# A change to a kernel

A Trainium2 kernel in raw Bass. Each change is traced through the code before it is run; then its result is given, and at the end why.

## The inputs

From the reference program:

~~~python
D_MODEL = 1024
BATCH = 1
SEQ = 2048
DEPTH = 1
CHUNK = 64
N_MEM = 256
ROPE_THETA = 10000.0
EPS = 1e-6
NEG = -1e30
SWA_HEADS = 8
SWA_KV_HEADS = 2
SWA_GROUP = SWA_HEADS // SWA_KV_HEADS
SWA_HEAD_DIM = 64
SWA_WINDOW = 128
SWA_WIN_CHUNKS = SWA_WINDOW // CHUNK
MLA_HEADS = 4
MLA_Q_RANK = 192
MLA_KV_RANK = 128
MLA_NOPE_DIM = 64
MLA_ROPE_DIM = 32
MLA_QK_DIM = MLA_NOPE_DIM + MLA_ROPE_DIM
MLA_V_DIM = 64
MLA_QBLOCK = 128
MEM_HEADS = 4
MEM_HEAD_DIM = 64
COL_SWA_Q = SWA_HEADS * SWA_HEAD_DIM
COL_SWA_K = SWA_KV_HEADS * SWA_HEAD_DIM
COL_SWA_V = SWA_KV_HEADS * SWA_HEAD_DIM
COL_MLA_Q = MLA_Q_RANK
COL_MLA_KV = MLA_KV_RANK
COL_MLA_KR = MLA_ROPE_DIM
COL_MEM_Q = MEM_HEADS * MEM_HEAD_DIM
COL_SIZES = (COL_SWA_Q, COL_SWA_K, COL_SWA_V, COL_MLA_Q, COL_MLA_KV, COL_MLA_KR, COL_MEM_Q)
D_IN = sum(COL_SIZES)
SPLIT_POINTS = tuple(int(v) for v in np.cumsum(COL_SIZES)[:-1])
D_FF = 4 * D_MODEL
kernel_name = "hybrid_swa_mla_memxattn_block"
def setup_inputs(seed: int = 0) -> dict:
    key = jax.random.key(seed)
    ks = jax.random.split(key, 24)
    f32 = jnp.float32
    def w(k, shape, fan_in):
        return jax.random.normal(k, shape, f32) * (fan_in ** -0.5)
    def gain(k, shape):
        return 1.0 + 0.02 * jax.random.normal(k, shape, f32)
    L = DEPTH
    return {
        "x": jax.random.normal(ks[0], (BATCH, SEQ, D_MODEL), f32),
        "mem": jax.random.normal(ks[1], (BATCH, N_MEM, D_MODEL), f32),
        "g_attn": gain(ks[2], (L, D_MODEL)),
        "w_in": w(ks[3], (L, D_MODEL, D_IN), D_MODEL),
        "swa_q_norm": gain(ks[4], (L, SWA_HEAD_DIM)),
        "swa_k_norm": gain(ks[5], (L, SWA_HEAD_DIM)),
        "swa_sinks": 0.5 * jax.random.normal(ks[6], (L, SWA_HEADS), f32),
        "mla_q_a_norm": gain(ks[7], (L, MLA_Q_RANK)),
        "mla_w_uq": w(ks[8], (L, MLA_Q_RANK, MLA_HEADS * MLA_QK_DIM), MLA_Q_RANK),
        "mla_kv_a_norm": gain(ks[9], (L, MLA_KV_RANK)),
        "mla_w_ukv": w(ks[10], (L, MLA_KV_RANK, MLA_HEADS * (MLA_NOPE_DIM + MLA_V_DIM)), MLA_KV_RANK),
        "mla_q_norm": gain(ks[11], (L, MLA_QK_DIM)),
        "mla_k_norm": gain(ks[12], (L, MLA_QK_DIM)),
        "mem_norm": gain(ks[13], (L, D_MODEL)),
        "mem_w_kv": w(ks[14], (L, D_MODEL, 2 * MEM_HEADS * MEM_HEAD_DIM), D_MODEL),
        "mem_q_norm": gain(ks[15], (L, MEM_HEAD_DIM)),
        "mem_k_norm": gain(ks[16], (L, MEM_HEAD_DIM)),
        "w_o": w(ks[17], (L, MIX_WIDTH, D_MODEL), MIX_WIDTH),
        "g_ffn": gain(ks[18], (L, D_MODEL)),
        "w_ff1": w(ks[19], (L, D_MODEL, D_FF), D_MODEL),
        "w_ff2": w(ks[20], (L, D_FF, D_MODEL), D_FF),
    }
def setup_inputs(seed=0):
    import zlib
    import numpy as np
    out = dict(_drawn_inputs(seed))
    spreads = {}
    factors = {'g_attn': 8.0,
     'swa_q_norm': 8.0,
     'swa_k_norm': 8.0,
     'swa_sinks': 8.0,
     'mla_q_a_norm': 8.0,
     'mla_kv_a_norm': 8.0,
     'mla_q_norm': 8.0,
     'mla_k_norm': 8.0,
     'mem_norm': 8.0,
     'mem_q_norm': 8.0,
     'mem_k_norm': 8.0,
     'g_ffn': 9.482}
    for name, (base, spread) in spreads.items():
        noise = np.random.default_rng([zlib.crc32(name.encode()), seed]).standard_normal(out[name].shape)
        drawn = base * np.exp(spread * noise) if base else spread * noise
        out[name] = __import__('jax').numpy.asarray(drawn.astype(out[name].dtype))
    for name, factor in factors.items():
        out[name] = (out[name] * factor).astype(out[name].dtype)
    return out
~~~

## The kernel

This version passes the check below. Parts that the changes do not touch are left out, as marked.

~~~python
from contextlib import ExitStack
import numpy as np
import concourse.bass as bass
from concourse import mybir
ALU = mybir.AluOpType
ACT = mybir.ActivationFunctionType
AX = mybir.AxisListType
F32 = mybir.dt.float32
F32R = mybir.dt.float32r
P = 128
SEQ, DM, FF = 2048, 1024, 4096
NMEM = 256
KD = DM // P
# ... lines 14 to 19 left out
LH, LQR, LKR, LN, LR, LV = 4, 192, 128, 64, 32, 64
LD = LN + LR
MH, MD = 4, 64
# ... lines 23 to 27 left out
C_MQ = C_KR + LR
DIN = C_MQ + MH * MD
CUTS = [(0, C_K), (C_K, C_KVA), (C_KVA, DIN)]
HP = SH // 2
VW = 66
# ... lines 33 to 45 left out
def tile_at(i, c):
    return Tile(n=2 * i + c, pair=i + c // 2, b=c % 2, r=None, reg=not isinstance(i, int))
# ... lines 48 to 52 left out
def wait(eng, sem, value, alone=True):
    if not isinstance(value, int) or value > 0:
        eng.wait_ge(sem, value)
    if alone and not isinstance(value, int) and eng.engine in ALONE:
        eng.sem_inc(ALONE[eng.engine], 1)
class Chain:
    def __init__(self, eng, sem, n, per_tile):
        self.eng, self.sem, self.n, self.per, self.k = eng, sem, n, per_tile, 0
# ... lines 61 to 67 left out
        wait(self.eng, self.sem, self.n * self.per + self.k)
    def end(self):
        assert self.k == self.per, (self.k, self.per)
def make_identity(pool, ident, sem):
    pool.memset(ident[:, :], 0.0).then_inc(sem, 1)
# ... lines 73 to 79 stand in the diff
        def ps(name, shape):
            return c.enter_context(nc.psum_tensor("m_" + name, shape, F32))
        def sem(name):
            return ctx.enter_context(nc.semaphore("m_" + name))
        NMT = NMEM // P
        KVW = 2 * MH * MD
        mem_at = nc.sbuf_base
        mem_x = sb("mem_x", [P, NMT, DM])
        g_row = sb("g_row", [P, DM])
        k_gain = sb("k_gain", [P, 2, MD])
        g_col = sb("g_col", [P, KD])
        junk = sb("junk", [P, DM], mybir.dt.bfloat16)
        sq = [sb(f"sq{b}", [P, MH * MD]) for b in range(NMT)]
        stat = [sb(f"stat{b}", [P, 8]) for b in range(NMT)]
# ... lines 94 to 114 stand in the diff
        g_col_loaded = sem("g_col_loaded")
        w_lo_done = sem("w_lo_done")
        mw_hi_done = sem("mw_hi_done")
        mw_lo_done = sem("mw_lo_done")
        act = sem("act_steps")
# ... lines 120 to 126 stand in the diff
        with nc.Block() as block:
# ... lines 128 to 135 stand in the diff
                sp.dma_start(k_gain[:, 1, :], A["mem_q_norm"][0:1, :].broadcast_to([P, MD])).then_inc(mem_loaded, 16)
                with nc.allow_non_contiguous_dma(reason="one gain per feature"):
                    sp.dma_start(g_col[:, :], A["g_attn"][0].rearrange("(k p) -> p k", p=P)).then_inc(g_col_loaded, 16)
# ... lines 139 to 154 stand in the diff
                pool.memset(half[:, :], -0.5).then_inc(ident_made, 1)
                pool.wait_ge(ident_made, 3)
                for k, cols, width, sums, n in ((1, slice(0, 1), DM, act, 1), (3, slice(4, 8), MD, dve_s, 3)):
                    for b in range(NMT):
                        pool.wait_ge(sums, step(n, b))
                        pool.tensor_scalar(stat[b][:, cols], stat[b][:, cols], 1.0 / width, EPS, ALU.mult, ALU.add).then_inc(pool_s, 1)
                    for b in range(NMT):
                        pool.wait_ge(pool_s, step(k, b))
                        pool.tensor_tensor(stat[b][:, cols], stat[b][:, cols], half[:, 0:cols.stop - cols.start], ALU.pow).then_inc(pool_s, 1)
# ... lines 164 to 171 stand in the diff
                        ac.wait_ge(act, step(1, b - 1))
                    ac.activation(junk[:, :], mem_x[:, b, :], ACT.Square, accum_out=stat[b][:, 0:1]).then_inc(act, 1)
                ac.wait_ge(mw_loaded, 16)
                for k in range(KD):
                    ac.activation(mw_hi[:, k, :], mw_raw[:, k, :], ACT.Copy).then_inc(mw_hi_done, 1)
                for b in range(NMT):
# ... lines 178 to 184 stand in the diff
                    ac.activation(kv[:, b, :], pM[b][:, :], ACT.Copy).then_inc(act, 1)
                for b in range(NMT):
                    ac.wait_ge(act, step(3, b))
# ... lines 188 to 195 stand in the diff
            @block.vector
            def _(dve):
# ... lines 198 to 204 stand in the diff
                for b in range(NMT):
                    dve.wait_ge(pool_s, step(2, b))
                    dve.scalar_tensor_tensor(out=xn[b][:, :], in0=mem_x[:, b, :], scalar=stat[b][:, 0:1],
                                             in1=g_row[:, :], op0=ALU.mult, op1=ALU.mult).then_inc(dve_s, 1)
                for k in range(KD):
                    dve.wait_ge(mw_hi_done, k + 1)
                    dve.tensor_tensor(mw_lo[:, k, :], mw_raw[:, k, :], mw_hi[:, k, :].bitcast(F32), ALU.subtract).then_inc(mw_lo_done, 1)
                for b in range(NMT):
# ... lines 213 to 220 stand in the diff
                for b in range(NMT):
                    dve.wait_ge(pool_s, step(4, b))
                    dve.tensor_tensor(kn[b][:, :, :], kv[:, b, 0:MH * MD].rearrange("p (h d) -> p h d", d=MD),
                                      stat[b][:, 4:8].rearrange("p (h a) -> p h a", a=1).broadcast_to([P, MH, MD]), ALU.mult).then_inc(dve_s, 1)
                dve.wait_ge(gain_made, 1)
                for b in range(NMT):
                    dve.wait_ge(dve_s, step(4, b))
                    dve.tensor_tensor(kn[b][:, :, :], kn[b][:, :, :],
                                      k_gain[:, 0, :].rearrange("p (a d) -> p a d", a=1).broadcast_to([P, MH, MD]), ALU.mult).then_inc(dve_s, 1)
                v = kv[:, :, MH * MD:].rearrange("p b (h d) -> p h b d", d=MD)
                for e in range(2):
# ... lines 232 to 239 stand in the diff
                                      ALU.subtract).then_inc(k_lo_done, 1)
            @block.tensor
            def _(pe):
                pe.wait_ge(ident_made, 2)
                for b in range(NMT):
                    pe.wait_ge(dve_s, step(1, b))
                    for k in range(KD):
                        ins = pe.transpose(pX[b][:, k, :], xn[b][:, k * P:(k + 1) * P], ident[:, :])
                    ins.then_inc(pe_s, 1)
                pe.wait_ge(mw_lo_done, KD)
                for b in range(NMT):
                    pe.wait_ge(dve_s, step(2, b))
                    products(pe, pM[b][:, :], [(xT_hi[b][:, k, :], xT_lo[b][:, k, :], mw_hi[:, k, :], mw_lo[:, k, :])
                                               for k in range(KD)]).then_inc(pe_s, 1)
                for b in range(NMT):
                    pe.wait_ge(dve_s, step(5, b))
                    for h in range(MH):
                        ins = pe.transpose(pT[b][:, h, :], kn[b][:, h, :], ident[:, :])
                    ins.then_inc(pe_s, 1)
def products(pe, out, parts, st=None, first=True, last=True):
    n = len(parts) * 3
    j = 0
    for l_hi, l_lo, r_hi, r_lo in parts:
        for a, b in ((l_hi, r_hi), (l_hi, r_lo), (l_lo, r_hi)):
            ins = pe.matmul(out, a, b, start=(first and j == 0), stop=(last and j == n - 1))
            j += 1
    if st is not None:
        st.add(ins)
    return ins
def over_heads(ap, n):
# ... lines 270 to 276 stand in the diff
    B_PE, R_PE, C_PE, D_PE = 3, 3, 2, 2
    N_ACT, N_POOL, N_DVE = 6, 3, 12
    H_ACT, H_DVE = 4, 4
    L_ACT, L_POOL, L_DVE = 4, 3, 10
    W_DVE, V_POOL = 6, 4
    sems = []
    with ExitStack() as c:
        def sb(name, shape, dt=F32):
            return c.enter_context(nc.sbuf_tensor("p_" + name, shape, dt))
        def ps(name, shape):
            return c.enter_context(nc.psum_tensor("p_" + name, shape, F32))
# ... lines 288 to 294 stand in the diff
        g_lat = sb("g_lat", [P, 2, LD])
        g_up = sb("g_up", [P, 3])
        uq_hi = sb("uq_hi", [P, 2, LH * LD], F32R)
        uq_lo = sb("uq_lo", [P, 2, LH * LD], F32R)
        ukv_hi = sb("ukv_hi", [P, LH * (LN + LV)], F32R)
        ukv_lo = sb("ukv_lo", [P, LH * (LN + LV)], F32R)
        consts = sb("consts", [P, 32])
        junk = sb("junk", [P, DM], mybir.dt.bfloat16)
# ... lines 303 to 306 left out
        stat_l = sb("stat_l", [P, 2, LH])
        xT_hi = [sb(f"xT_hi{b}", [P, KD, P], F32R) for b in range(2)]
        xT_lo = [sb(f"xT_lo{b}", [P, KD, P], F32R) for b in range(2)]
        proj = sb("proj", [P, DIN])
        sq = sb("sq", [P, DIN])
# ... lines 312 to 317 left out
        lq = sb("lq", [P, LH, LD])
        lkv = sb("lkv", [P, LH, LN + LV])
        sq_lq = sb("sq_lq", [P, LH, LD])
# ... lines 321 to 326 left out
        lv = sb("lv", [P, LH, 2, VW], F32R)
# ... lines 328 to 339 left out
        p_lo = sb("p_lo", [P, 2, SH * CHUNK], F32R)
        mo = [sb(f"mo{b}", [P, HP, P]) for b in range(2)]
        pP = [ps(f"pP{j}", [P, 512]) for j in range(2)]
        pG = ps("pG", [P, 1024])
        pB = ps("pB", [P, 512])
# ... lines 345 to 351 stand in the diff
        up_hi, up_lo = sem("up_hi"), sem("up_lo")
        const_made, first_tops = sem("const_made"), sem("first_tops")
        x_squared, x_rms = sem("x_squared"), sem("x_rms")
        x_turned, x_hi_done, x_lo_done = sem("x_turned"), sem("x_hi_done"), sem("x_lo_done")
        projected = sem("projected")
# ... lines 357 to 368 left out
        m_stored, lv_stored = sem("m_stored"), sem("lv_stored")
# ... lines 370 to 380 left out
                body(0, s)
        def first(t):
            return not t.reg and t.n == 0
        def next_of(t):
# ... lines 385 to 391 stand in the diff
            @block.sync
            def _(sp):
                def span(t):
                    return bass.ds(t.n * P, P)
                def load_x(t):
                    wait(sp, x_turned, t.n - 1)
                    wait(sp, x_squared, t.n - 1)
                    sp.dma_start(x[t.b][:, :], A["x"][0, span(t), :]).then_inc(x_loaded[t.b], 16)
                def load_tab_s(t):
                    wait(sp, n_dve, (t.n - 1) * N_DVE)
                    sp.dma_start(tab_s[t.b][:, :], A["rope"][span(t), 0:ROPE_W]).then_inc(tab_s_loaded[t.b], 16)
# ... lines 403 to 409 stand in the diff
                with nc.allow_non_contiguous_dma(reason="one gain per feature"):
# ... lines 411 to 417 stand in the diff
                for h in range(SH + SKV):
                    gain = A["swa_q_norm"] if h < SH else A["swa_k_norm"]
                    sp.dma_start(g_qk[:, h, :], gain[0:1, :].broadcast_to([P, SD])).then_inc(gains_loaded, 16)
                sp.dma_start(sink_raw[:, :], A["swa_sinks"][0:1, :].broadcast_to([P, SH])).then_inc(sink_loaded, 16)
                for n in range(2):
                    load_tab_s(tile_at(0, n))
                    load_tab_l(tile_at(0, n))
                def body(i, s):
                    t = tile_at(i, s + 2)
                    if live(t, NT) and (t.reg or t.n >= 2):
                        load_x(t)
                    t = tile_at(i, s)
                    if live(t, NT) and (t.reg or t.n >= 2):
                        load_tab_s(t)
                    t = tile_at(i, s - 1)
# ... lines 433 to 435 left out
                    if live(t, NT):
                        wait(sp, lv_lo_done, t.n + 1)
                        sp.dma_start(S["v"][:, :, bass.ds(t.n, 1), :, :].rearrange("p h a e d -> p h (a e d)"), lv[:, :, :, :].bitcast(F32).rearrange("p h e d -> p h (e d)")).then_inc(lv_stored, 16)
                    t = tile_at(i, s - 3)
                    if live(t, NT):
                        wait(sp, out_made, (t.n + 1) * 2)
                        sp.dma_start(S["mix"][:, :, span(t)], mo[t.b][:, :, :]).then_inc(mo_stored[t.b], 16)
                    t = tile_at(i, s - 1)
                    if live(t, NT):
                        wait(sp, m_hi_done, t.n + 1)
                        sp.dma_start(S["q_mem"][0, 0:MD, :, span(t)], m_hi[:, :, :].bitcast(F32)).then_inc(m_stored, 16)
                        wait(sp, m_lo_done, t.n + 1)
                        sp.dma_start(S["q_mem"][1, 0:MD, :, span(t)], m_lo[:, :, :].bitcast(F32)).then_inc(m_stored, 16)
                    t = tile_at(i, s - 3)
                    if live(t, NT):
                        for j, dst in enumerate((S["q_mla"], S["k_mla"])):
                            wait(sp, l_hi_done, t.n * 2 + 1 + j)
                            sp.dma_start(dst[0, 0:LD, :, span(t)], l_hi[j][:, :, :].bitcast(F32)).then_inc(l_stored[j], 16)
# ... lines 454 to 459 stand in the diff
                for done in mo_stored:
                    wait(sp, done, 16 * NT // 2)
            @block.gpsimd
            def _(pool):
# ... lines 464 to 480 left out
                for e in range(2):
                    wait(pool, const_made, 9 + e)
                    pool.memset(lv[:, :, e, LV:].bitcast(F32), 1.0 - e).then_inc(const_made, 1)
# ... lines 484 to 486 left out
                def body(i, s):
                    t = tile_at(i, s - 1)
                    if live(t, NT):
# ... lines 490 to 497 left out
                        pool.tensor_scalar(kr[:, t.b, :], proj[:, C_KR:C_MQ], 1.0, 1.0, ALU.mult, ALU.mult).then_inc(kr_kept, 1)
# ... lines 499 to 510 left out
                    if live(t, NT):
                        wait(pool, x_squared, t.n + 1)
                        pool.tensor_scalar(stat_x[t.b][:, 1:2], stat_x[t.b][:, 0:1], 1.0 / DM, EPS, ALU.mult, ALU.add).then_inc(x_rms, 1)
# ... lines 514 to 517 left out
                    if live(t, NT):
# ... lines 519 to 522 left out
                        pool.tensor_tensor(lv[:, :, 1, 0:LV], lkv[:, :, LN:], lv[:, :, 0, 0:LV].bitcast(F32), ALU.subtract).then_inc(lv_lo_done, 1)
# ... lines 524 to 535 left out
            def _(ac):
                ac.preload_act_table(ACT.Exp)
                def prepare():
                    wait(ac, sink_loaded, 16)
                    for n in range(2):
                        for e in range(2):
                            half = slice(e * CHUNK, (e + 1) * CHUNK)
                            ac.activation(sink[half, n * HP:(n + 1) * HP], sink_raw[half, :].rearrange("p (k e) -> p k e", e=2)[:, :, e],
                                          ACT.Copy, scale=1.0 / SCALE).then_inc(sink_made, 1)
                    wait(ac, up_loaded, 16 * 3)
                    wait(ac, g_up_loaded, 16 * 3)
                    for k, (r, w) in enumerate(UP):
                        ac.activation(up_his[k][0:r, :], up_raw[k][0:r, :], ACT.Copy, scale=g_up[0:r, k:k + 1]).then_inc(up_hi, 1)
# ... lines 549 to 554 left out
                def body(i, s):
                    t = tile_at(i, s - 2)
                    if live(t, NT):
# ... lines 558 to 560 left out
                        st.add(ac.activation(lat_hi[:, :, :], pC[:, 0:3 * P].rearrange("p (a q) -> p a q", q=P), ACT.Copy))
                        wait(ac, r_turned, t.n * R_PE + 2)
                        wait(ac, scored, t.n)
                        st.add(ac.activation(q_hi[:, :, :, :].rearrange("d n h q -> d h n q"),
                                             pG[0:SD, :].rearrange("d (h n q) -> d h n q", h=SH, n=2), ACT.Copy))
                        wait(ac, r_turned, t.n * R_PE + 3)
                        src = pB[0:SD, 0:SKV * P].rearrange("d (g n q) -> d g n q", g=SKV, n=2)
                        st.add(ac.activation(k_hi[t.b][:, :, 0:2, :], src, ACT.Copy))
                        st.add(ac.activation(k_hi[1 - t.b][:, :, 2, :], src[:, :, 1, :], ACT.Copy))
                        st.end()
                    t = tile_at(i, s - 3)
                    if live(t, NT):
                        wait(ac, p_turned, t.n + 1)
                        wait(ac, weighed, t.n)
                        ac.activation(p_hi[:, :, :], pD[:, :].rearrange("p (n q) -> p n q", n=2), ACT.Copy).then_inc(p_hi_done, 1)
# ... lines 576 to 583 stand in the diff
                    t = tile_at(i, s - 1)
                    if live(t, NT):
                        st = Chain(ac, lat_made, t.n, 2)
                        wait(ac, n_pool, t.n * N_POOL + 2)
                        wait(ac, r_turned, (t.n - 1) * R_PE + 1)
                        st.add(ac.activation(lat[:, 0:2, :].rearrange("p a q -> p (a q)")[:, 0:LQR], proj[:, C_QA:C_KVA], ACT.Copy,
                                             scale=stat[:, 14:15]))
                        st.add(ac.activation(lat[:, 2, :], proj[:, C_KVA:C_KR], ACT.Copy, scale=stat[:, 15:16]))
                        st.end()
                    t = tile_at(i, s - 2)
                    if live(t, NT):
# ... lines 595 to 597 left out
                        up_q = pB[:, 0:LH * LD].rearrange("p (h d) -> p h d", d=LD)
                        st.add(ac.activation(lq[:, :, :], up_q, ACT.Copy))
                        st.add(ac.activation(sq_lq[:, :, :], up_q, ACT.Square))
# ... lines 601 to 605 left out
                        ac.activation(prob[:, :, 0:KEYS + 1], prob[:, :, 0:KEYS + 1], ACT.Exp, scale=SCALE).then_inc(exp_done, 1)
                        wait(ac, lv_stored, 16 * t.n)
                        ac.activation(lv[:, :, 0, 0:LV], up_kv[:, :, LN:], ACT.Copy).then_inc(lv_hi_done, 1)
# ... lines 609 to 611 left out
                    if live(t, NT):
# ... lines 613 to 615 left out
                        for e in range(2):
                            ac.activation(mo[t.b][e * SD:(e + 1) * SD, :, :].rearrange("d k (n q) -> d k n q", n=2),
                                          src[:, :, :, e, :], ACT.Copy).then_inc(out_made, 1)
                    t = tile_at(i, s + 1)
                    if live(t, NT):
                        wait(ac, x_loaded[t.b], 16 * (t.pair + 1))
# ... lines 622 to 625 left out
                    if live(t0, NT):
                        wait(ac, v_split, t0.n * V_POOL)
                        wait(ac, lat_made, 2 * t0.n)
                        keep(n0, t0, 1)
                    t = tile_at(i, s + 1)
                    if live(t, NT):
                        wait(ac, x_turned, t.n + 1)
                        wait(ac, projected, (t.n - 1) * B_PE)
                        ac.activation(xT_hi[t.b][:, :, :], pG[:, :].rearrange("p (k q) -> p k q", q=P), ACT.Copy).then_inc(x_hi_done, 1)
                    t = tile_at(i, s - 1)
                    if live(t, NT):
                        wait(ac, m_turned, t.n + 1)
                        wait(ac, m_stored, 32 * t.n)
                        ac.activation(m_hi[:, :, :], pB[0:MD, :].rearrange("p (h q) -> p h q", q=P), ACT.Copy).then_inc(m_hi_done, 1)
                    t = tile_at(i, s - 3)
                    if live(t, NT):
                        for j, src in enumerate((pC[0:LD, :], pD[0:LD, 0:LH * P])):
                            wait(ac, l_turned, t.n * D_PE + 1 + j)
                            wait(ac, l_stored[j], 32 * t.n)
                            ac.activation(l_hi[j][:, :, :], src.rearrange("p (h q) -> p h q", q=P), ACT.Copy).then_inc(l_hi_done, 1)
                    if live(t0, NT):
                        wait(ac, kr_kept, t0.n)
                        wait(ac, n_dve, (t0.n - 1) * N_DVE + 8)
# ... lines 649 to 652 left out
            def _(dve):
                wait(dve, const_made, FILLS)
                def prepare():
                    wait(dve, g_up_loaded, 16 * 3)
                    for k, (r, w) in enumerate(UP):
                        wait(dve, up_hi, k + 1)
                        dve.scalar_tensor_tensor(out=up_los[k][0:r, :], in0=up_raw[k][0:r, :], scalar=g_up[0:r, k:k + 1],
                                                 in1=up_his[k][0:r, :].bitcast(F32), op0=ALU.mult, op1=ALU.subtract).then_inc(up_lo, 1)
                    wait(dve, gains_loaded, 16 * 12)
                    wait(dve, sink_made, 4)
                def body(i, s):
# ... lines 664 to 706 left out
                    if live(tw, NT):
# ... lines 708 to 710 left out
                        if first(t):
                            dve.tensor_reduce(tops[:, 0:HP], src[:, 0:HP, 0:CHUNK], AX.X, ALU.max).then_inc(first_tops, 1)
# ... lines 713 to 789 left out
            def _(pe):
                def cut(t, j):
# ... lines 792 to 794 left out
                    products(pe, pP[(t.b + j) % 2][:, 0:z - a],
                             [(xT_hi[t.b][:, k, :], xT_lo[t.b][:, k, :], W["in_hi"][:, k, a:z], W["in_lo"][:, k, a:z])
                              for k in range(KD)]).then_inc(projected, 1)
                def body(i, s):
                    t0 = tile_at(i, s)
                    if live(t0, NT):
                        wait(pe, x_lo_done, t0.n + 1)
                        cut(t0, 0)
                    t = tile_at(i, s - 2)
                    if live(t, NT):
# ... lines 805 to 813 left out
                        if first(t):
                            wait(pe, up_lo, 3)
# ... lines 816 to 834 left out
                    if live(t, NT):
                        wait(pe, x_loaded[t.b], 16 * (t.pair + 1))
# ... lines 837 to 890 left out
KH = KD // 2
# ... lines 892 to 897 left out
def attend_and_project(nc, ctx, ident, F, A, S):
# ... lines 899 to 908 left out
    RX, RW = 4, 3
# ... lines 910 to 913 left out
        heads.append(dict(D=MD, causal=False, q="q_mem", k="k_mem", v="v_mem", h=h, out=(2 + h // 2, h % 2)))
        heads.append(dict(D=LD, causal=True, q="q_mla", k="k_mla", v="v", h=h, out=(h // 2, h % 2)))
# ... lines 916 to 958 left out
    for U, x in enumerate(units):
        first, last = chunk_slot[x["chunks"][0]], chunk_slot[x["chunks"][-1]]
# ... lines 961 to 980 left out
    for u in range(NU + 1):
        local = [(t, 0) for t in range(QT * u, QT * u + QT)] if u < NU else []
        other = [(t, 1) for t in range(QT * u - QT, QT * u)] if u else []
        if u == NU:
            first = ready[u - 1]
# ... lines 986 to 1009 left out
    for v, (t, part) in enumerate(visits):
        first, half, last = (portion_slot[v * 2 * KH + i] for i in (0, KH - 1, 2 * KH - 1))
# ... lines 1012 to 1037 left out
    with ExitStack() as c:
        def sb(name, shape, dt=F32):
            return c.enter_context(nc.sbuf_tensor(f"a_{name}", shape, dt))
        def ps(name, shape):
            return c.enter_context(nc.psum_tensor(f"a_{name}", shape, F32))
        sems = []
        def sem(name):
            sems.append(nc.alloc_semaphore(f"a_{name}"))
            return sems[-1]
# ... lines 1047 to 1070 left out
        g_col = sb("g_col", [P, KD])
# ... lines 1072 to 1095 left out
        w_hi_done, w_lo_done, g_loaded = sem("w_hi_done"), sem("w_lo_done"), sem("g_loaded")
        swa_loaded = [sem(f"swa_loaded{b}") for b in range(2)]
        x_loaded = [sem(f"x_loaded{b}") for b in range(RX)]
# ... lines 1099 to 1112 left out
        with nc.Block() as block:
            @block.sync
            def _(sp):
                with nc.allow_non_contiguous_dma(reason="one gain per feature"):
                    sp.dma_start(g_col[:, :], A["g_ffn"][0].rearrange("(k p) -> p k", p=P)).then_inc(g_loaded, 16)
                for s in slots:
                    for n in of("kp_load", s):
# ... lines 1120 to 1122 left out
                        sp.dma_start(kp_hi[1:hd["D"] + 1, b, 0:w].bitcast(F32), S[hd["k"]][0, 0:hd["D"], hd["h"], j * CW:j * CW + w]).then_inc(kp_loaded[b], 16)
                    for U in of("q_load", s):
# ... lines 1125 to 1127 left out
                        sp.dma_start(q_hi[1:D + 1, b, :].bitcast(F32), S[hd["q"]][0, 0:D, hd["h"], c_]).then_inc(q_loaded[b], 16)
                    for U in of("ql_load", s):
# ... lines 1130 to 1132 left out
                        sp.dma_start(q_lo[1:D + 1, b, :].bitcast(F32), S[hd["q"]][1, 0:D, hd["h"], c_]).then_inc(ql_loaded[b], 16)
                    for n in of("k_load", s):
# ... lines 1135 to 1137 left out
                        for e, k in enumerate((k_hi, k_lo)):
                            sp.dma_start(k[1:hd["D"] + 1, b, 0:w].bitcast(F32), S[hd["k"]][e, 0:hd["D"], hd["h"], j * CW:j * CW + w]).then_inc(k_loaded[b], 16)
                    for n in of("v_load", s):
# ... lines 1141 to 1143 left out
                        sp.dma_start(vals[:, b, 0:w // P, :, :].bitcast(F32).rearrange("p t e d -> p (t e d)"),
                                     S[hd["v"]][:, hd["h"], j * T:j * T + w // P, :, :].rearrange("p t e d -> p (t e d)")).then_inc(v_loaded[b], 16)
# ... lines 1146 to 1238 left out
            def _(ac):
                ac.preload_act_table(ACT.Exp)
                ac.wait_ge(const_made, 9)
                for s in slots:
                    if 0 <= s < N:
                        U, k, c0, d0 = steps[s]
                        scale = float(units[U]["hd"]["D"]) ** -0.5
# ... lines 1246 to 1369 left out
            def _(pe):
                pe.wait_ge(q_filled, 1)
                pe.wait_ge(k_filled, 1)
                for s in slots:
# ... lines 1374 to 1408 left out
                    if 0 <= r < N:
# ... lines 1410 to 1417 left out
                        products(pe, pO[U % 2][0:VW, c0:], [(vt[:, 0, :], vt[:, 1, :], p_hi[r % RP][:, c0:], p_lo[r % RP][:, c0:])],
                                 first=(k == 0), last=(r + 1 == end_of(U))).then_inc(pv_done, 1)
                    for v, a, k in of("portion", s):
# ... lines 1421 to 1425 left out
                        if v == 0 or row >= KH and v == visit_of[0, 1]:
                            pe.wait_ge(w_lo_done, row + 1)
                        ins = products(pe, y_bank(v, a)[:, :], [(m_hi[b][:, k, :], m_lo[b][:, k, :], w_hi[:, row, cols_o], w_lo[:, row, cols_o])],
                                       first=(k == 0), last=(k == KH - 1))
# ... lines 1430 to 1457 left out
def mlp(nc, ctx, F, A, S, out):
# ... lines 1459 to 1461 left out
    with ExitStack() as c:
# ... lines 1463 to 1465 left out
        def ps(name, shape):
            return c.enter_context(nc.psum_tensor(f"f_{name}", shape, F32))
        def sem(name):
            return ctx.enter_context(nc.semaphore(f"f_{name}"))
# ... lines 1470 to 1501 left out
        w_summed, w_hi_done, w_lo_done = sem("w_summed"), sem("w_hi_done"), sem("w_lo_done")
# ... lines 1503 to 1508 left out
        stored = [sem(f"stored{b}") for b in range(2)]
# ... lines 1510 to 1516 left out
        x_loaded = sem("x_loaded")
# ... lines 1518 to 1560 left out
        with nc.Block() as block:
            @block.sync
            def _(sp):
                def load_t(p, j):
                    wait(sp, made[j], UNITS * p)
                    sp.dma_start(t_raw[j][:, :, :], S["hop"][p, j]).then_inc(t_loaded[j], 16)
                for j in range(4, NOPS):
                    load_t(0, j)
                wait(sp, w_lo_done, 6)
                wait(sp, w_summed, 4)
                load_w1(sp, F, 2, 0, 2)
                def store(u):
                    for k, (x, done, count) in enumerate(((a11, a11_made, u.n + 1), (a12, a12_made, u.n + 1), (s2, a_summed, 4 * u.n + 2),
# ... lines 1574 to 1577 left out
                        sp.dma_start(S["aop"][k, bass.ds(u.c, 1), :, cols].rearrange("a p t -> (a p) t"), x[u.par][:, :]).then_inc(stored[u.par], 16)
# ... lines 1579 to 1584 left out
                def load_step(s):
# ... lines 1586 to 1590 left out
                    if q == 0:
                        wait(sp, stored[k % 2], 16 * NOPS * ((UNITS + k) // 2 + 1))
                    sp.dma_start(a_raw[s % AR][:, :], S["aop"][q, k]).then_inc(a_loaded[s % AR], 16)
                    if s < WRG:
                        wait(sp, w_lo_done, NOPS * N1)
# ... lines 1596 to 1600 left out
                    if q in ENDS and k == 6:
# ... lines 1602 to 1604 left out
                        for b in range(8):
                            wait(sp, y_stored, 16 * 8 * turn[q])
                            sp.dma_start(xs(q, b), S["x2"][rows_of(i, b), l * HD:(l + 1) * HD]).then_inc(x_loaded, 16)
# ... lines 1608 to 1615 left out
                def body(at):
# ... lines 1617 to 1624 left out
                    if later is not None:
                        wait(sp, w_lo_done, NOPS * (later.n - 2) + 6)
# ... lines 1627 to 1640 left out
            def _(pool):
                def sum_w1(u):
# ... lines 1643 to 1645 left out
                    wait(pool, w_lo_done, NOPS * (u.n - 1))
# ... lines 1647 to 1652 left out
                def sum_a(u):
# ... lines 1654 to 1656 left out
                    wait(pool, stored[b], 16 * NOPS * u.pair)
# ... lines 1658 to 1684 left out
                for s in range(STEPS):
# ... lines 1686 to 1689 left out
                    if q in ENDS and k == 6:
                        y, after = {Q2: (y2, Q1), Q4: (y3, Q7), Q5: (y3, Q7), Q3: (y2, Q5)}[q]
                        for b in range(8):
                            wait(pool, x_loaded, 16 * 8 * (turn[q] + 1))
# ... lines 1694 to 1696 left out
            def _(ac):
                def split_w1(u, j):
# ... lines 1699 to 1702 left out
                    ac.activation(w1_hi[j][:, :, :], left(u, j), ACT.Copy).then_inc(w_hi_done, 1)
                def split_t(p, j):
                    wait(ac, t_loaded[j], 16 * (p + 1))
                    ac.activation(t_hi[j][:, :, :], t_raw[j][:, :, :], ACT.Copy).then_inc(t_hi_done, 1)
                def keep_p1(u):
                    wait(ac, made[P1], u.n + 1)
                    wait(ac, c11_read, u.n)
                    ac.activation(p1[:, :], bank[P1][:, :], ACT.Copy).then_inc(p1_kept, 1)
# ... lines 1711 to 1716 left out
                def split_step(s):
# ... lines 1718 to 1725 left out
                    ac.activation(w2_hi[w][:, :], right_raw(s), ACT.Copy).then_inc(w2_hi_done, 1)
                    wait(ac, a_loaded[a], 16 * (s // AR + 1))
                    ac.activation(a_hi[a][:, :], a_raw[a][:, :], ACT.Copy).then_inc(a_hi_done, 1)
                first = unit_at(0, 0, 0)
# ... lines 1730 to 1768 left out
                for s in range(2, STEPS):
                    if s == KT + 4:
                        for b in range(8):
                            wait(ac, y_made, b + 1)
                            ac.activation(y2[:, b, :], banks2[b][:, :], ACT.Copy).then_inc(y_read, 1)
                    split_step(s)
            @block.vector
            def _(dve):
                def split_w1(u, j):
                    wait(dve, w_hi_done, NOPS * u.n + j + 1)
                    dve.tensor_tensor(w1_lo[j][:, :, :], left(u, j), w1_hi[j][:, :, :].bitcast(F32), ALU.subtract).then_inc(w_lo_done, 1)
# ... lines 1780 to 1818 left out
                first = unit_at(0, 0, 0)
# ... lines 1820 to 1823 left out
                def body(at):
# ... lines 1825 to 1847 left out
                    wait(dve, stored[u.par], 16 * NOPS * u.pair)
# ... lines 1849 to 1891 left out
            def _(pe):
                def product(u, j):
                    wait(pe, w_lo_done, NOPS * u.n + j + 1)
# ... lines 1895 to 1926 left out
def hybrid_block(nc, x, mem, g_attn, w_in, swa_q_norm, swa_k_norm, swa_sinks, mla_q_a_norm, mla_w_uq,
                 mla_kv_a_norm, mla_w_ukv, mla_q_norm, mla_k_norm, mem_norm, mem_w_kv, mem_q_norm,
                 mem_k_norm, w_o, g_ffn, w_ff1, w_ff2, rope, out):
    A = dict(x=x, mem=mem, g_attn=g_attn, w_in=w_in, swa_q_norm=swa_q_norm, swa_k_norm=swa_k_norm,
# ... lines 1931 to 1934 left out
    def dram(name, shape, dt=F32):
        return nc.dram_tensor(f"s_{name}", shape, dt, kind="Internal").ap()
    S = dict(
        mix=dram("mix", [P, HP, SEQ]),
        q_mem=dram("q_mem", [2, MD, MH, SEQ]), k_mem=dram("k_mem", [2, MD, MH, NMEM]),
        v_mem=dram("v_mem", [P, MH, NMEM // P, 2, VW]),
        q_mla=dram("q_mla", [2, LD, LH, SEQ]), k_mla=dram("k_mla", [2, LD, LH, SEQ]),
        v=dram("v", [P, LH, NT, 2, VW]),
        x2=dram("x2", [SEQ, DM]), x_local=dram("x_local", [SEQ, DM]), hop=dram("hop", [2, NOPS, P, KH, ROWS_BLK]),
        aop=dram("aop", [NOPS, HF // P, P, 2 * ROWS_BLK]))
    with ExitStack() as ctx:
        alone = ctx.enter_context(nc.semaphore("alone"))
        for e in (nc.gpsimd, nc.sync, nc.tensor):
            ALONE[e.engine] = alone
        ident = ctx.enter_context(nc.sbuf_tensor("ident", [P, P], F32))
# ... lines 1950 to 1957 stand in the diff
                     w1_raw=[nc.alloc_sbuf_tensor_at(f"w1_raw{b}", [P, 2, KD, P], F32, offset=base + 65536 + 8192 * b) for b in range(2)],
                     w1_loaded=[ctx.enter_context(nc.semaphore(f"w1_loaded{b}")) for b in range(2)],
                     w1_view=A["w_ff1"][0].rearrange("(k p) f -> p k f", p=P))
            TOP = [base + 16384 * j for j in range(4)]
            F["t_hi"] = [nc.alloc_sbuf_tensor_at(f"f_t_hi{j}", [P, KH, ROWS_BLK], F32R, offset=o) for j, o in enumerate(TOP)]
            F["t_lo"] = [nc.alloc_sbuf_tensor_at(f"f_t_lo{j}", [P, KH, ROWS_BLK], F32R, offset=o + 8192) for j, o in enumerate(TOP)]
            F["t_raw"] = [nc.alloc_sbuf_tensor_at(f"f_t_raw{j}", [P, KH, ROWS_BLK], F32, offset=o + 8192) for j, o in enumerate(TOP)]
            F["t_loaded"] = [ctx.enter_context(nc.semaphore(f"f_t_loaded{j}")) for j in range(NOPS)]
            F["t_hi_done"], F["t_lo_done"] = (ctx.enter_context(nc.semaphore(f"f_t_{x}_done")) for x in ("hi", "lo"))
            attend_and_project(nc, ctx, ident, F, A, S)
            room = c.enter_context(nc.sbuf_tensor("room", [P, 204 * 256], F32))
            mlp(nc, ctx, F, A, S, out)
INPUTS = ["x", "mem", "g_attn", "w_in", "swa_q_norm", "swa_k_norm", "swa_sinks", "mla_q_a_norm", "mla_w_uq",
          "mla_kv_a_norm", "mla_w_ukv", "mla_q_norm", "mla_k_norm", "mem_norm", "mem_w_kv", "mem_q_norm",
          "mem_k_norm", "w_o", "g_ffn", "w_ff1", "w_ff2"]
def kernel(**inputs):
# ... lines 1974 to 1977 left out
    for name, a in [(n, inputs[n]) for n in INPUTS] + [("rope", rope_table())]:
        a = np.ascontiguousarray(a)
        arrays[f"in_{name}"] = a
        args.append(nc.dram_tensor(f"in_{name}", a.shape, mybir.dt.from_np(a.dtype), kind="ExternalInput").ap())
# ... lines 1982 to 1985 left out
~~~

## The check

Each version is built for the chip and then run in the instruction-level simulator with its race detector on. The run must end, and the outputs must be finite and agree with the reference within bounds. A version can fail by a data race, a semaphore race, a deadlock, NaN or inf, wrong values, a read of memory that it has not written, or a refusal by the build. The simulator fills memory that was never written with NaN and refuses most reads of bytes that still belong to an earlier tile.

## Change 1, to the kernel above

~~~diff
--- before.py
+++ after.py
@@ -73,7 +73,7 @@
     pool.wait_ge(sem, 1)
     pool.affine_select(out=ident[:, :], in_=ident[:, :], compare_op=ALU.not_equal, fill=1.0,
                        base=0, pattern=[[-1, P]], channel_multiplier=1).then_inc(sem, 1)
-def memory_keys_and_weights(nc, ctx, ident, A, S, W):
+def memory_keys_and_weights(nc, ctx, ident, A, S, W, X):
     with ExitStack() as c:
         def sb(name, shape, dt=F32):
             return c.enter_context(nc.sbuf_tensor("m_" + name, shape, dt))
@@ -94,21 +94,24 @@
         half = sb("half", [P, 8])
         xn_at = nc.sbuf_base
         xn = [sb(f"xn{b}", [P, DM]) for b in range(NMT)]
+        xT_at = nc.sbuf_base
         xT_hi = [sb(f"xT_hi{b}", [P, KD, P], F32R) for b in range(NMT)]
         xT_lo = [sb(f"xT_lo{b}", [P, KD, P], F32R) for b in range(NMT)]
+        mw_at = nc.sbuf_base
         mw_raw = sb("mw_raw", [P, KD, KVW])
         mw_hi = sb("mw_hi", [P, KD, KVW], F32R)
         mw_lo = sb("mw_lo", [P, KD, KVW], F32R)
         w_raw = [sb(f"w_raw{b}", [P, 2, DIN]) for b in range(2)]
-        kv = sb("kv", [P, NMT, KVW])
+        w_raw.append(nc.alloc_sbuf_tensor_at("m_w_raw2", [P, 2, DIN], F32, offset=mem_at))
+        kv = nc.alloc_sbuf_tensor_at("m_kv", [P, NMT, KVW], F32, offset=mw_at)
         kn = [sb(f"kn{b}", [P, MH, MD]) for b in range(NMT)]
         k_hi, k_lo = (nc.alloc_sbuf_tensor_at(f"m_k_{x}", [MD, MH, NMEM], F32R, offset=xn_at + 4 * DM * b) for b, x in enumerate(("hi", "lo")))
-        v_out = nc.alloc_sbuf_tensor_at("m_v_out", [P, MH, NMT, 2, VW], F32R, offset=mem_at)
+        v_out = nc.alloc_sbuf_tensor_at("m_v_out", [P, MH, NMT, 2, VW], F32R, offset=xT_at)
         pX = [ps(f"pX{b}", [P, KD, P]) for b in range(NMT)]
         pM = [ps(f"pM{b}", [P, KVW]) for b in range(NMT)]
         pT = [ps(f"pT{b}", [MD, MH, P]) for b in range(NMT)]
         mem_loaded, mw_loaded = sem("mem_loaded"), sem("mw_loaded")
-        w_loaded = [sem(f"w_loaded{b}") for b in range(2)]
+        w_loaded = [sem(f"w_loaded{b}") for b in range(3)]
         ident_made = sem("ident_made")
         gain_made = sem("gain_made")
         w_hi_done = sem("w_hi_done")
@@ -120,7 +123,7 @@
         pool_s = sem("pool_steps")
         dve_s = sem("dve_steps")
         pe_s = sem("pe_steps")
-        stored = sem("stored")
+        stored = X["kv_stored"]
         v_hi_done, v_lo_done, k_lo_done = sem("v_hi_done"), sem("v_lo_done"), sem("k_lo_done")
         def step(k, b):
             return (k - 1) * NMT + b + 1
@@ -128,8 +131,8 @@
             @block.sync
             def _(sp):
                 def load_w(j):
-                    sp.dma_start(w_raw[j % 2][:, :, :], A["w_in"][0, 2 * j * P:2 * (j + 1) * P, :].rearrange("(a p) n -> p a n", p=P)
-                                 ).then_inc(w_loaded[j % 2], 16)
+                    sp.dma_start(w_raw[j % 3][:, :, :], A["w_in"][0, 2 * j * P:2 * (j + 1) * P, :].rearrange("(a p) n -> p a n", p=P)
+                                 ).then_inc(w_loaded[j % 3], 16)
                 sp.dma_start(mem_x[:, :, :], A["mem"][0].rearrange("(t p) d -> p t d", p=P)).then_inc(mem_loaded, 16)
                 sp.dma_start(g_row[:, :], A["mem_norm"][0:1, :].broadcast_to([P, DM])).then_inc(mem_loaded, 16)
                 sp.dma_start(k_gain[:, 0, :], A["mem_k_norm"][0:1, :].broadcast_to([P, MD])).then_inc(mem_loaded, 16)
@@ -139,16 +142,18 @@
                 sp.dma_start(mw_raw[:, :, :], A["mem_w_kv"][0].rearrange("(k p) n -> p k n", p=P)).then_inc(mw_loaded, 16)
                 load_w(0)
                 load_w(1)
-                for j in range(2, KD // 2):
-                    sp.wait_ge(w_lo_done, 2 * (j - 1))
-                    load_w(j)
+                sp.wait_ge(dve_s, step(1, NMT - 1))
+                load_w(2)
+                for t in range(2):
+                    sp.dma_start(X["x"][t][:, :], A["x"][0, t * P:(t + 1) * P, :]).then_inc(X["loaded"][t], 16)
+                sp.wait_ge(w_lo_done, 2)
+                load_w(3)
                 sp.wait_ge(v_lo_done, 3)
                 sp.dma_start(S["v_mem"], v_out[:, :, :, :, :].bitcast(F32)).then_inc(stored, 16)
                 sp.wait_ge(act, step(5, NMT - 1))
                 sp.dma_start(S["k_mem"][0, 0:MD], k_hi[:, :, :].bitcast(F32)).then_inc(stored, 16)
                 sp.wait_ge(k_lo_done, NMT)
                 sp.dma_start(S["k_mem"][1, 0:MD], k_lo[:, :, :].bitcast(F32)).then_inc(stored, 16)
-                sp.wait_ge(stored, 16 * 3)
             @block.gpsimd
             def _(pool):
                 make_identity(pool, ident, ident_made)
@@ -164,8 +169,8 @@
             @block.scalar
             def _(ac):
                 def w_high(k):
-                    ac.wait_ge(w_loaded[k // 2 % 2], 16 * (k // 4 + 1))
-                    ac.activation(W["in_hi"][:, k, :], w_raw[k // 2 % 2][:, k % 2, :], ACT.Copy, scale=g_col[:, k:k + 1]).then_inc(w_hi_done, 1)
+                    ac.wait_ge(w_loaded[k // 2 % 3], 16 * (k // 6 + 1))
+                    ac.activation(W["in_hi"][:, k, :], w_raw[k // 2 % 3][:, k % 2, :], ACT.Copy, scale=g_col[:, k:k + 1]).then_inc(w_hi_done, 1)
                 ac.wait_ge(mem_loaded, 64)
                 for b in range(NMT):
                     if b:
@@ -178,7 +183,7 @@
                     ac.wait_ge(pe_s, step(1, b))
                     ac.activation(xT_hi[b][:, :, :], pX[b][:, :, :], ACT.Copy).then_inc(act, 1)
                 ac.wait_ge(g_col_loaded, 16)
-                for k in range(4):
+                for k in range(KD):
                     w_high(k)
                 for b in range(NMT):
                     ac.wait_ge(pe_s, step(2, b))
@@ -188,8 +193,6 @@
                     ac.activation(sq[b][:, :], kv[:, b, 0:MH * MD], ACT.Square).then_inc(act, 1)
                 v = kv[:, :, MH * MD:].rearrange("p b (h d) -> p h b d", d=MD)
                 ac.activation(v_out[:, :, :, 0, 0:MD], v, ACT.Copy).then_inc(v_hi_done, 1)
-                for k in range(4, KD):
-                    w_high(k)
                 for b in range(NMT):
                     ac.wait_ge(pe_s, step(3, b))
                     ac.activation(k_hi[:, :, b * P:(b + 1) * P], pT[b][:, :, :], ACT.Copy).then_inc(act, 1)
@@ -198,7 +201,7 @@
                 def w_low(j):
                     for k in (2 * j, 2 * j + 1):
                         dve.wait_ge(w_hi_done, k + 1)
-                        dve.scalar_tensor_tensor(out=W["in_lo"][:, k, :], in0=w_raw[j % 2][:, k % 2, :], scalar=g_col[:, k:k + 1],
+                        dve.scalar_tensor_tensor(out=W["in_lo"][:, k, :], in0=w_raw[j % 3][:, k % 2, :], scalar=g_col[:, k:k + 1],
                                                  in1=W["in_hi"][:, k, :].bitcast(F32), op0=ALU.mult, op1=ALU.subtract).then_inc(w_lo_done, 1)
                 dve.wait_ge(mem_loaded, 64)
                 dve.tensor_tensor(k_gain[:, 0, :], k_gain[:, 0, :], k_gain[:, 1, :], ALU.mult).then_inc(gain_made, 1)
@@ -213,8 +216,8 @@
                     dve.wait_ge(act, step(2, b))
                     dve.tensor_tensor(xT_lo[b][:, :, :], pX[b][:, :, :], xT_hi[b][:, :, :].bitcast(F32), ALU.subtract).then_inc(dve_s, 1)
                 dve.wait_ge(g_col_loaded, 16)
-                w_low(0)
-                w_low(1)
+                for j in range(KD // 2):
+                    w_low(j)
                 for b in range(NMT):
                     dve.wait_ge(act, step(4, b))
                     dve.tensor_reduce(stat[b][:, 4:8], sq[b][:, :].rearrange("p (h d) -> p h d", d=MD), AX.X, ALU.add).then_inc(dve_s, 1)
@@ -232,8 +235,6 @@
                     dve.memset(v_out[:, :, :, e, MD:].bitcast(F32), 1.0 - e).then_inc(v_lo_done, 1)
                 dve.wait_ge(v_hi_done, 1)
                 dve.tensor_tensor(v_out[:, :, :, 1, 0:MD], v, v_out[:, :, :, 0, 0:MD].bitcast(F32), ALU.subtract).then_inc(v_lo_done, 1)
-                w_low(2)
-                w_low(3)
                 for b in range(NMT):
                     dve.wait_ge(act, step(5, b))
                     dve.tensor_tensor(k_lo[:, :, b * P:(b + 1) * P], pT[b][:, :, :], k_hi[:, :, b * P:(b + 1) * P].bitcast(F32),
@@ -270,7 +271,7 @@
     return ap.rearrange("p (a d) -> p a d", a=1).broadcast_to([ap.shape[0], n, ap.shape[1]])
 def over_width(ap, d):
     return ap.rearrange("p (n a) -> p n a", a=1).broadcast_to([ap.shape[0], ap.shape[1], d])
-def front(nc, ctx, ident, A, S, W):
+def front(nc, ctx, ident, A, S, W, X):
     SCALE = float(SD) ** -0.5
     KEYS = 2 * CHUNK
     NB8 = 2 * HP
@@ -288,7 +289,7 @@
         def sem(name):
             sems.append(nc.alloc_semaphore("p_" + name))
             return sems[-1]
-        x = [sb(f"x{b}", [P, DM]) for b in range(2)]
+        x = X["x"]
         tab_s = [sb(f"tab_s{b}", [P, ROPE_W]) for b in range(2)]
         tab_l = [sb(f"tab_l{b}", [P, ROPE_L]) for b in range(2)]
         g_qk = sb("g_qk", [P, SH + SKV, SD])
@@ -345,7 +346,7 @@
         pC = ps("pC", [P, 512])
         pD = ps("pD", [P, 1024])
         gains_loaded, sink_loaded, sink_made = sem("gains_loaded"), sem("sink_loaded"), sem("sink_made")
-        x_loaded = [sem(f"x_loaded{b}") for b in range(2)]
+        x_loaded = X["loaded"]
         tab_s_loaded = [sem(f"tab_s_loaded{b}") for b in range(2)]
         tab_l_loaded = [sem(f"tab_l_loaded{b}") for b in range(2)]
         up_loaded, g_up_loaded = sem("up_loaded"), sem("g_up_loaded")
@@ -385,7 +386,7 @@
             return t.n + 1 if t.reg else min(t.n + 1, NT - 1)
         FILLS = 11
         UP = ((P, LH * LD), (LQR - P, LH * LD), (LKR, LH * (LN + LV)))
-        up_raw = (sq[:, 0:LH * LD], sq[:, 512:512 + LH * LD], proj[:, 0:LH * (LN + LV)])
+        up_raw = [x[:, :, :].rearrange("p h d -> p (h d)") for x in (lq, sq_lq, lkv)]
         up_his = (uq_hi[:, 0, :], uq_hi[:, 1, :], ukv_hi[:, :])
         up_los = (uq_lo[:, 0, :], uq_lo[:, 1, :], ukv_lo[:, :])
         with nc.Block() as block:
@@ -403,7 +404,6 @@
                 def load_tab_l(t):
                     wait(sp, l_dve, (t.n - 1) * L_DVE)
                     sp.dma_start(tab_l[t.b][:, :], A["rope"][span(t), ROPE_W:]).then_inc(tab_l_loaded[t.b], 16)
-                load_x(tile_at(0, 0))
                 for k, (r, w) in enumerate(UP):
                     src = A["mla_w_uq"][0, k * P:k * P + r, :] if k < 2 else A["mla_w_ukv"][0]
                     sp.dma_start(up_raw[k][0:r, :], src).then_inc(up_loaded, 16)
@@ -411,7 +411,6 @@
                     for k, (r, w) in enumerate(UP):
                         gain = A["mla_q_a_norm"][0, k * P:k * P + r] if k < 2 else A["mla_kv_a_norm"][0]
                         sp.dma_start(g_up[0:r, k:k + 1], gain.rearrange("(p a) -> p a", a=1)).then_inc(g_up_loaded, 16)
-                load_x(tile_at(0, 1))
                 for dst, src in ((g_lat[:, 0, :], A["mla_q_norm"][0:1, :].broadcast_to([P, LD])),
                                  (g_lat[:, 1, :], A["mla_k_norm"][0:1, :].broadcast_to([P, LD]))):
                     sp.dma_start(dst, src).then_inc(gains_loaded, 16)
@@ -454,6 +453,7 @@
                             wait(sp, l_lo_done, t.n * 2 + 1 + j)
                             sp.dma_start(dst[1, 0:LD, :, span(t)], l_lo[j][:, :, :].bitcast(F32)).then_inc(l_stored[j], 16)
                 steps(sp, body)
+                sp.wait_ge(X["kv_stored"], 16 * 3)
                 for done in (*l_stored, m_stored):
                     wait(sp, done, 32 * NT)
                 wait(sp, lv_stored, 16 * NT)
@@ -576,8 +576,6 @@
                     t0 = tile_at(i, s)
                     n0 = Chain(ac, n_act, t0.n, N_ACT)
                     if live(t0, NT):
-                        if first(t0):
-                            wait(ac, up_lo, 3)
                         wait(ac, n_dve, (t0.n - 1) * N_DVE + 7)
                         wait(ac, x_rms, (t0.n + 1) * 2)
                         keep(n0, t0, 0)
@@ -1950,8 +1948,11 @@
         with ExitStack() as c:
             W = dict(in_hi=c.enter_context(nc.sbuf_tensor("w_in_hi", [P, KD, DIN], F32R)),
                                 in_lo=c.enter_context(nc.sbuf_tensor("w_in_lo", [P, KD, DIN], F32R)))
-            memory_keys_and_weights(nc, ctx, ident, A, S, W)
-            front(nc, ctx, ident, A, S, W)
+            X = dict(x=[c.enter_context(nc.sbuf_tensor(f"p_x{b}", [P, DM], F32)) for b in range(2)],
+                     loaded=[ctx.enter_context(nc.semaphore(f"p_x_loaded{b}")) for b in range(2)],
+                     kv_stored=ctx.enter_context(nc.semaphore("m_stored")))
+            memory_keys_and_weights(nc, ctx, ident, A, S, W, X)
+            front(nc, ctx, ident, A, S, W, X)
         with ExitStack() as c:
             base = nc.sbuf_base
             F = dict(base=base,
~~~

### Trace

1. The diff, in order.
 - The signature of `memory_keys_and_weights` gains `X`.
 - Overlays: `w_raw[2]` at `mem_at`, `kv` at `mw_at`, `v_out` at `xT_at`. `w_loaded` becomes three semaphores.
 - `stored` becomes `X["kv_stored"]`, which outlives the phase.
 - `load_w` uses `j % 3`. The SP order changes, two loads of `X["x"]` are added, and `sp.wait_ge(stored, 16 * 3)` is removed from the phase.
 - ACT `w_high` covers all eight k before `kv`, and DVE `w_low` covers all four j early.
 - `front` takes `x` and `x_loaded` from `X`. `up_raw` moves to `lq`, `sq_lq`, `lkv`, and both first `load_x` calls go.
 - SP waits for `kv_stored` after `steps(sp, body)`. ACT loses `wait(ac, up_lo, 3)`. `X` is allocated beside `W`.

2. Space in the memory phase, in bytes per partition. DIN = 512+128+128+192+128+32+256 = 1376. `ident` 512, W 88064, X 8192, `mem_x` 8192, `g_row` 4096, `k_gain` 512, `g_col` 32, `junk` 2048, `sq` 2048, `stat` 64, `half` 32, `xn` 8192, xT 16384, mw 49152, two `w_raw` 22016, `kn` 2048. The sum is 211584. The Trainium skill's SBUF page gives about 208 KiB usable. It fits with about 1,200 to spare; keeping `kv` separate would not have fitted.

3. Does `w_raw[2]` (11008 bytes) destroy live data? It covers `mem_x` (8192) and 2816 bytes of `g_row`. SP waits `dve_s >= step(1, 1) = 2`, which means both `xn` products are done. Each waited on `pool_s`, and Pool waited on `act` 1 and 2, the Squares that read `mem_x`. `k_gain` begins at 12288, past the end. Closed.

4. Slot counts. Loads j=0,1,2,3 go to slots 0,1,2,0. ACT k=0 waits for `w_loaded[0]` 16, k=2 for `w_loaded[1]` 16, k=4 for `w_loaded[2]` 16, and k=6 for `w_loaded[0]` 16*(6//6+1)=32. Load 3 waits for `w_lo_done >= 2`, which follows DVE k=0,1, which follows ACT k=0,1. ACT's wait for 16 is therefore past before the second increment starts. DVE reads through `w_hi_done`.

5. Can the new order deadlock? ACT k=6 needs load 3, which needs DVE `w_low(0)`. DVE reaches that after `xT_lo`, which needs only `act` 4, incremented before `w_high(0)`. SP's wait for `dve_s` 2 depends only on the early loads. No cycle.

6. `kv` over `mw_raw` k=0,1 (4096 bytes). ACT writes it after `pe_s` 3. PE had waited `mw_lo_done` 8, so every DVE read of `mw_raw` is done, and each of those waited for ACT's `mw_hi_done`. Ordered.

7. `v_out` is 4*2*2*66*4 = 4224 bytes, over `xT_hi[0]` and 128 bytes of `xT_hi[1]`. ACT writes it after `pe_s` 4, when both `pM` products are done. The DVE memsets follow `dve.wait_ge(act, step(4, b))`, up to `act` 8, itself after `pe_s` 4. No old reader remains.

8. x prefetch. `X["x"][0]` and `[1]` have their own space and get 16 each. The front body loads only `t.n >= 2` and consumers wait `16 * (t.pair + 1)`, so tiles 0 and 1 see 16 and later ones 32 upward. The count holds.

9. `up_raw`. The widths are 384, 384 and 512, matching UP. The comprehension's `x` is local to it. ACT overwrites `lq` and `sq_lq` only from the up-projection, and PE has `if first(t): wait(pe, up_lo, 3)` in the same stage; that covers DVE's reads of raw and, through `up_hi`, ACT's. The `lkv` writer is left out. `proj` and `sq` no longer hold raw weights, so the removed ACT wait has nothing left to guard there.

10. The removed final wait: who keeps `v_out`, `k_hi` and `k_lo` intact until their stores have read them? The last SP line of the phase is now `sp.dma_start(S["k_mem"][1, 0:MD], k_lo...)`, with nothing after it. Offsets from the byte after X: `mem_x` 0, `g_row` 8192, `k_gain` 12288, `g_col` 12800, `junk` 12832, `sq` 14880, `stat` 16928, `half` 16992, `xn_at` 17024, `xT_at` 25216. The store sources are `k_hi` 17024..21120, `k_lo` 21120..25216 and `v_out` 25216..29440.

11. The front reuses these bytes, since its `p_` tensors begin at the same offset 0. Without `tab_s`, `tab_l` and four left-out lines, the order is `g_qk` 2560, `g_lat` 768, `g_up` 12, `uq` 6144, `ukv` 4096, `consts` 128, `junk` 2048, about 15760 in all. Then come `stat_l` and the four xT tensors, 16384 bytes. With small tables the xT group starts near 17500..18500 and runs past 33000, over `k_hi`, `k_lo` and `v_out`. Larger tables would put `junk` or `uq_hi`/`ukv_hi` there, which are also written early. The exact overlap depends on ROPE_W and the left-out lines, but some front tensor holds those bytes either way.

12. Does anything order those writes after the stores? The ACT write `ac.activation(xT_hi[t.b]...)` waits for `x_turned` and `projected`. PE's transpose waits for `x_loaded`, whose DMAs were issued before the stores and say nothing of them. `kv_stored` is waited on only after `steps(sp, body)`, when all tiles have been issued. Could a later SP load's completion serve? The skill's DMA page says completion is not FIFO per issuing engine, and the waits of the first `xT_hi` write are on no such load. Could the end of the block serve? An engine rendezvous orders the stores' issue; the skill's DMA page makes the full semaphore increment the sign that a DMA is finished, and no printed line waits for it before the block ends. How the block's exit treats DMAs in flight is not printed.

13. Timing. The skill puts a DMA's fixed cost near 2 µs, and the `k_lo` store is issued at the very end of the phase. `x` is already loaded, so the front's Square, transposes and `xT_hi` copy can start at once. The overlap is real in time as well as in order.

14. Weighing. The overlays, slot counts, prefetch and `up_raw` move all close. What stays open is the reads by the three store DMAs against the front's first writes to the same SBUF bytes, with their only wait moved past those writes. The forecast is a data race, met early in the front phase; the doubt left is what the block exit does.

Verdict before the run: it fails with a data race (chance of passing: 30 in 100).

### Result

The version failed with a data race.

~~~text
RaceCondition: Single-core race (core 0)
WRITE(p_junk) without proper synchronization with prior op READ(m_k_hi_51) that updates m_stored to 32, but this WRITE only waited on m_stored >= 0. The prior op is SDMA packets on HWDGE queue of SP (qSPDynamicHW) engines 0,1,2,3,4,5,6,7,8,9,10,11,12,13,14,15 (#13 on engine 0).
Prior Instruction I-74 :  SP DMACopy wait:S[m_act_steps]>=10 out=[dt.float32@s_k_mem_set:[[1024, 64], [1, 1024]]] in=[dt.float32@m_k_hi_51_set:[[1024, 64], [1, 1024]]] queue=qSPDynamicHW mode=Copy oob_is_err=True cce_op=AluOpType.bypass single_packet=False ant_dge_precooked=False  update:S[m_stored]+=16
Current Instruction I-1365 : ACT Activation wait:S[p_x_loaded0]>=16 out=[dt.bfloat16@p_junk_set:[[1024, 128], [1, 1024]], dt.float32@p_stat_x0_set:[[4, 128], [1, 1]]] in=[dt.float32@p_x0_set:[[1024, 128], [1, 1024]], 0, 1, 0] func=ActivationFunctionType.Square  update:S[p_x_squared]++1
~~~

## Trying a fix

Steps 10 to 12 found this fault: the 32 is m_stored after the m_k_hi_51 store, the 0 is what the p_junk Square counted, and p_x_loaded0 proves nothing about stores. Several engines write those bytes, so SP's full wait belongs before the phase's block ends.

~~~diff
--- before.py
+++ after.py
@@ -155,4 +155,5 @@
                 sp.wait_ge(k_lo_done, NMT)
                 sp.dma_start(S["k_mem"][1, 0:MD], k_lo[:, :, :].bitcast(F32)).then_inc(stored, 16)
+                sp.wait_ge(stored, 16 * 3)
             @block.gpsimd
             def _(pool):
~~~

The count of 48 needs all three stores in full, so `v_out`, `k_hi` and `k_lo` are read before any engine enters the front; the kernel before the change relied on the same line. SP's later wait then holds already. No space is added, and the overlays and the x prefetch stay. The remaining risk is a second fault behind `up_raw`, whose `lkv` writer and neighbours are left out. Chance of passing: 88 in 100.

The patched version passed the check.

The run confirms that restoring `sp.wait_ge(stored, 16 * 3)` cures the race; the patched version was not run on a chip. That "Several engines write those bytes" rests partly on left-out lines and on ROPE_W. That a wait on SP alone holds back the other engines rests on the block's end, whose code is not printed; the pass bears it out. Given up is the stores' overlap with the front's start, and SP's late wait is now redundant. `kv_stored` waits in each front engine that writes those bytes could keep more overlap, untested.

## Why change 1 failed

The rule comes from the DMA page: an engine can count on a DMA being finished with its bytes once its full semaphore increment has arrived, and completion is not FIFO per issuing engine. Before the change, SP's wait as its last act in the memory phase protected the sources. A chip is exposed too: Square output could go to `S["k_mem"]` as key data. No run on a chip shows whether the timing makes that happen.

The trace in hindsight. The forecast was right. Steps 10 and 12 decided it: the last wait removed, and `kv_stored` awaited "only after `steps(sp, body)`". Step 2's 211584, step 10's offsets and step 11's 15760 (exactly 15756, given as "about") recount correctly. Step 11 rested on left-out lines and the unprinted ROPE_W; it named `junk` as one candidate, and the message picks `p_junk`. Step 12 traced the later `xT_hi` write, while the reported one is the Square. The result settles the doubt about the block exit: the checker does not take it as a wait on the stores. Step 13 states as fact an overlap in time that no message measures: the report shows only a missing order, and no printed line of the memory phase waits for `x` to land. Step 14 counts the `up_raw` move as closed, although step 9 had not seen the `lkv` writer. The overlays, slot counts, prefetch and `up_raw` move drew no message in the patched version.

To carry over. When a wait on SP's store DMAs is moved or removed, check that their full count, or that of a DMA issued later on the same queue and run on the same SDMA engines, is still awaited, directly or through a chain of waits, before any compute engine first overwrites the bytes that they read. A load issued earlier on the same queue does not stand in for it.
